# A change to a kernel

A Trainium2 kernel in raw Bass. Each change is traced through the code before it is run; then its result is given, and at the end why.

## The inputs

From the reference program:

~~~python
D_MODEL = 1024
BATCH = 1
SEQ = 512
DEPTH = 2
GRID_W = 64
CTX_LEN = 256
CHUNK = 128
A_GROUPS = 4
A_W = D_MODEL // 2
A_GROUP_DIM = A_W // A_GROUPS
B_HEAD_DIM = 64
B_W = D_MODEL // 2
B_HEADS = B_W // B_HEAD_DIM
WIN_H = 8
WIN_W = 16
MIX_IN = 2 * A_W + 3 * B_W
MIX_OUT = A_W + B_W
CONV_K = 31
CONV_W = D_MODEL
FFN = 4 * D_MODEL
N_EVEN = (DEPTH + 1) // 2
N_ODD = DEPTH // 2
EPS = 1e-6
NEG = -1e30
CHUNK_2 = 64
Q_BLOCK = 128
N_A_LAYERS = DEPTH // 2
N_B_LAYERS = DEPTH - N_A_LAYERS
HEAD_DIM = 64
FOX_HEADS = D_MODEL // HEAD_DIM
DIFF_HEADS = D_MODEL // (2 * HEAD_DIM)
DIFF_V_DIM = 2 * HEAD_DIM
D_FF = 2816
CONV_WIDTH = 3
ROPE_THETA = 10000.0
LN_EPS = 1e-5
RMS_EPS = 1e-5
DN_ALPHA = (2 * DEPTH) ** 0.25
DN_BETA = (8 * DEPTH) ** -0.25
_drawn_inputs = setup_inputs
def setup_inputs(seed=0):
    out = dict(first_inputs(seed))
    for name, value in second_inputs(seed + 1).items():
        if name != "x":
            out[name + "_2"] = value
    return out
def setup_inputs(seed=0):
    import zlib
    import numpy as np
    out = dict(_drawn_inputs(seed))
    spreads = {}
    factors = {'ctx': 83.264,
     'ln_v_g': 23.121,
     'b_sp': 10.768,
     'rpb': 64.0,
     'b_pw1': 8.0,
     'b_dw': 7.974,
     'ln_c_g': 5.343,
     'ln_c_b': 8.0,
     'b_pw2': 8.0,
     'b_lambda_2': 3.184,
     'b_subln_g_2': 83.556,
     'ffn_conv_b_2': 6.414,
     'c_ctx': 8.0}
    for name, (base, spread) in spreads.items():
        noise = np.random.default_rng([zlib.crc32(name.encode()), seed]).standard_normal(out[name].shape)
        drawn = base * np.exp(spread * noise) if base else spread * noise
        out[name] = __import__('jax').numpy.asarray(drawn.astype(out[name].dtype))
    for name, factor in factors.items():
        out[name] = (out[name] * factor).astype(out[name].dtype)
    return out
~~~

## The kernel

This version passes the check below. Parts that the changes do not touch are left out, as marked.

~~~python
import concourse.bass as bass
from concourse import mybir
from contextlib import ExitStack
F32 = mybir.dt.float32
F32R = mybir.dt.float32r
ALU = mybir.AluOpType
ACT = mybir.ActivationFunctionType
AX = mybir.AxisListType
ALPHA = (2 * 2) ** 0.25
NRAW = 4
NHL = 2
NEGV = -1e30
EPS = (1e-6, 1e-5)
VEC_LAYOUT = [
    ("c", 16), ("b_mod", 96), ("norm_g", 32), ("b_pw1", 16), ("w_dw", 248), ("b_dw", 8),
    ("ln_c_g", 8), ("ln_c_b", 8), ("b_pw2", 8), ("final_g", 8), ("subln_g", 1),
    ("fcw", 264), ("fcb", 88), ("lag", 16), ("lab", 16), ("lfg", 16), ("lfb", 16),
    ("b_f", 1), ("lam", 4), ("eps", 2),
]
VC = {}
_at = 0
for _n, _w in VEC_LAYOUT:
    VC[_n] = _at
    _at += _w
NVEC = _at
class Prog:
    def __init__(self):
        self.q = {n: [] for n in ("pe", "act", "dve", "pool", "sp")}
        self.cnt = {}
    @staticmethod
    def flat(w):
        if w is None:
            return []
        if isinstance(w, tuple) and len(w) == 2 and isinstance(w[0], str):
            return [w]
        return [y for x in w for y in Prog.flat(x)]
    def op(self, eng, sem, fn, *waits, by=1):
        waits = self.flat(waits)
        self.cnt[sem] = self.cnt.get(sem, 0) + by
        self.q[eng].append((waits, fn, sem, by))
        return (sem, self.cnt[sem])
    def pe(self, sem, steps, *waits):
        fns = [s for s in steps if s is not None]
        pending = self.flat(waits)
        for n, s in enumerate(fns):
            if isinstance(s, (tuple, list)):
                pending += self.flat(s)
                continue
            last = n == len(fns) - 1
            if last:
                return self.op("pe", sem, s, *pending)
            self.q["pe"].append((tuple(pending), s, None, 0))
            pending = []
    def steps(self, steps):
        for s in steps:
            if s is None or isinstance(s, (tuple, list)):
                self.q["pe"].append((self.flat(s), None, None, 0))
            else:
                self.q["pe"].append(((), s, None, 0))
    def done(self):
        return [(s, v) for s, v in self.cnt.items() if not s.startswith("dma")]
    def play(self, eng_name, eng, sems):
        seen = {}
        for waits, fn, sem, by in self.q[eng_name]:
            need = {}
            for s, v in waits:
                need[s] = max(v, need.get(s, 0))
            for s, v in need.items():
# ... lines 69 to 74 left out
            if sem is not None:
                ins.then_inc(sems[sem], by)
def MM(out, lhsT, rhs, start, stop, **kw):
    return lambda e: e.matmul(out, lhsT, rhs, start=start, stop=stop, **kw)
def TR(out, in_, ident):
    return lambda e: e.transpose(out, in_, ident)
def TT(out, a, b, op):
    return lambda e: e.tensor_tensor(out, a, b, op)
def TS(out, a, s1, s2, op0, op1=None):
    if op1 is None:
        return lambda e: e.tensor_scalar(out, a, s1, None, op0)
    return lambda e: e.tensor_scalar(out, a, s1, s2, op0, op1)
def STT(out, a, s, b, op0, op1):
    return lambda e: e.scalar_tensor_tensor(out=out, in0=a, scalar=s, in1=b, op0=op0, op1=op1)
def CP(out, a):
    return lambda e: e.tensor_copy(out, a)
def AC(out, a, f, **kw):
    return lambda e: e.activation(out, a, f, **kw)
def DMA(out, a):
    return lambda e: e.dma_start(out, a)
def program(nc, I, out):
    P = Prog()
    op = P.op
    ctx = ExitStack()
    with ctx:
        base = [(nc.sbuf_base + 31) // 32 * 32]
        def at(name, shape, dt, off):
            return nc.alloc_sbuf_tensor_at(name, shape, dt, offset=off)
        def grab(nbytes):
            o = base[0]
            base[0] += (nbytes + 31) // 32 * 32
            return o
        def sb(name, shape, dt=F32):
            n = 4
            for s in shape[1:]:
                n *= s
            return at(name, shape, dt, grab(n))
        RAW = [sb(f"RAW{i}", [128, 2048]) for i in range(NRAW)]
        WHI = [sb(f"WHI{i}", [128, 2048], F32R) for i in range(NHL)]
        WLO = [sb(f"WLO{i}", [128, 2048], F32R) for i in range(NHL)]
        X = sb("X", [128, 8, 512])
        HHI = sb("HHI", [128, 8, 512], F32R)
        HLO = sb("HLO", [128, 8, 512], F32R)
        gofs = grab(32768)
        qofs = grab(16384)
        GHI = at("GHI", [128, 8, 512], F32R, gofs)
        GLO = at("GLO", [128, 8, 512], F32R, gofs + 16384)
# ... lines 122 to 124 left out
        CX = at("CX", [128, 8, 256], F32, gofs)
        HCHI = at("HCHI", [128, 8, 256], F32R, gofs + 8192)
        HCLO = at("HCLO", [128, 8, 256], F32R, gofs + 16384)
        KC = at("KC", [128, 4, 256], F32, gofs + 24576)
        VCX = at("VCX", [128, 2, 512], F32, gofs + 28672)
        YP = at("YP", [128, 8, 542], F32, gofs)
        ACC = sb("ACC", [128, 2048])
        VEC = sb("VEC", [128, NVEC])
        IDT = sb("IDT", [128, 128])
        ONE = sb("ONE", [128, 128])
        SC = sb("SC", [128, 16])
        MOD = sb("MOD", [128, 96])
        MODC = sb("MODC", [128, 16])
        AB = sb("AB", [128, 64])
        SM = sb("SM", [128, 64])
        CM = sb("CM", [128, 128])
        NRM = sb("NRM", [128, 48])
        sofs = base[0]
        room = nc.sbuf_usable_end - sofs
        NT = 14
        assert room >= 16 * 2048, room
        S1, S2 = [at(f"S{i + 1}", [128, 512], F32, sofs + 2048 * (14 + i)) for i in range(2)]
        T = [at(f"T{i}", [128, 512], F32, sofs + 2048 * i) for i in range(NT)]
        PS = [ctx.enter_context(nc.psum_tensor(f"PS{i}", [128, 512], F32)) for i in range(8)]
        def V(name, i=0, p=128):
            return VEC[0:p, VC[name] + i:VC[name] + i + 1]
        def load(name, dst, src, *w):
            return op("sp", "dma_" + name, DMA(dst, src), *w, by=16)
# ... lines 153 to 155 left out
        def w_chunk(w, row0, nk, cols):
            pieces, at_ = [], 0
            for c0, n in cols:
                pieces.append((at_, n, w[row0:row0 + nk * 128, c0:c0 + n].rearrange("(k p) c -> p k c", p=128)))
                at_ += n
            chunks.append(("w", nk, at_, pieces))
        def m_chunk(l, blk, kt):
            chunks.append(("m", l, (blk, kt), I["w_mod"][l, kt * 128:(kt + 1) * 128, blk * 2048:(blk + 1) * 2048]))
        def mods(l, blk):
            return [(l, blk, kt) for kt in range(8)]
        def mix(ws, ms, end=0):
            n = 0
            for i, w in enumerate(ws):
                w_chunk(*w)
                while n < min(len(ms), (i + 1) * len(ms) // (len(ws) - end)):
                    m_chunk(*ms[n])
                    n += 1
        def cols(w, row0, nk, c0, c1):
            return [(w, row0, nk, [(c, 256)]) for c in range(c0, c1, 256)]
# ... lines 175 to 180 left out
        def ffn_ws(l):
            ws = []
            for qd in range(4):
                ws += cols(I["w_ff1"][l], 0, 8, qd * 1024, (qd + 1) * 1024)
                ws += cols(I["w_ff2"][l], qd * 1024, 8, 0, 1024)
            return ws
# ... lines 187 to 192 left out
        GRP = [(0, 8), (8, 8), (16, 6)]
        def cffn_ws(l):
            ws = []
            for g0, n in GRP:
                ws += [(I["ffn_w_in"][l], 0, 8, [(m * 128, 128), (2816 + m * 128, 128)]) for m in range(g0, g0 + n)]
                ws += cols(I["ffn_w_out"][l], g0 * 128, n, 0, 1024)
            return ws
# ... lines 200 to 205 left out
        def fetch(i, *free):
            if i >= len(chunks):
                return
            s = i % NRAW
            kind = chunks[i][0]
            if kind == "m":
                raw_tok[i] = op("sp", f"dma_raw{s}", DMA(RAW[s][:, :], chunks[i][3]), *free, by=16)
            else:
                _, nk, n, pieces = chunks[i]
                view = RAW[s][:, 0:nk * n].rearrange("p (k c) -> p k c", c=n)
                for a, m, src in pieces:
                    raw_tok[i] = op("sp", f"dma_raw{s}", DMA(view[:, :, a:a + m], src), *free, by=16)
# ... lines 218 to 226 left out
        def split(i, low="dve"):
            _, nk, n, _ = chunks[i]
            j = nsplit[0]
            nsplit[0] += 1
            s = j % NHL
            free = hl_free.get(j - NHL)
            w = nk * n
            hi = op("act", "a_whi", AC(WHI[s][:, 0:w], RAW[i % NRAW][:, 0:w], ACT.Copy), raw_tok[i], free)
            lo = op(low, "d_wlo" if low == "dve" else "g_wlo", TT(WLO[s][:, 0:w], RAW[i % NRAW][:, 0:w], WHI[s][:, 0:w], ALU.subtract), hi, raw_tok[i], free)
            hl[i] = (j, lo)
            fetch(i + NRAW, lo)
# ... lines 238 to 254 left out
        ahead = [0]
# ... lines 256 to 290 left out
        def go_on():
            run_ahead(cur[0] - 1)
        bank = {b: None for b in range(8)}
        gb = [0]
        GB = (0, 1, 2, 5, 6)
        HALF = (slice(0, 256), slice(256, 512))
        def next_bank():
            gb[0] = (gb[0] + 1) % 5
            return GB[gb[0]]
        inject = []
        def group(groups):
            for g in groups[:-1]:
                P.steps(g)
                if inject:
                    inject[0][0] -= 1
                    if inject[0][0] <= 0:
                        inject.pop(0)[1]()
            return P.pe("p_gemm", groups[-1])
        def three(o, ch, c0, M, k, x, half, last):
            hi, lo = ch[2][:, k, c0:c0 + M], ch[3][:, k, c0:c0 + M]
            xh, xl, xt = x
            if half is not None:
                sl = HALF[half]
                xh, xl = xh[:, sl], xl[:, sl]
                if isinstance(xt, list):
                    xt = xt[half]
            return [xt, MM(o, hi, xh, k == 0, False), MM(o, hi, xl, False, False), MM(o, lo, xh, False, last)]
        def feat_unit(ch, c0, M, src, N=512, half=None):
            nk = ch[0]
            b = next_bank()
            o = PS[b][0:M, 0:N if half is None else 256]
            gs = [three(o, ch, c0, M, k, src[k], half, k == nk - 1) for k in range(nk)]
            gs[0] = [ch[4], bank[b]] + gs[0]
            t = group(gs)
            hl_free[ch[5]] = t
            return b, o, t
# ... lines 327 to 394 left out
            def unit(m, half, between=None):
                b, o, t = feat_unit(ch[m // 2 - 2], m % 2 * 128, 128, src, half=half)
                if between is not None:
                    between()
                norm_feed(nm, m, half, upd(m, b, o, t, HALF[half]))
                return t
# ... lines 401 to 407 left out
            def two(k):
                norm_apply(nm, 0, k)
                norm_apply(nm, 0, k + 1)
# ... lines 411 to 433 left out
        def tile(n=512):
            i = tn[0]
            tn[0] = (i + 1) % NT
            return i, T[i][:, 0:n], tfree.get(i)
        def fence():
            d = P.done()
            for i in range(NT):
                tfree[i] = d
            return d
        pend = []
        def stat_flush():
            while pend:
                sem, steps, w, after = pend.pop(0)
                after(P.pe(sem, steps, *w))
# ... lines 448 to 457 left out
            def after(m, i=i):
                tfree[i] = m
                stat[0] = m
# ... lines 461 to 463 left out
        def rsqrt(v, y, a, tok):
            t = op("dve", "d_nrm", TS(y.bitcast(mybir.dt.int32), v.bitcast(mybir.dt.int32), -0.5, 1597463007.0,
                                      ALU.mult, ALU.add), tok)
            for _ in range(3):
                t = op("dve", "d_nrm", TT(a, y, y, ALU.mult), t)
                t = op("dve", "d_nrm", STT(a, a, -0.5, v, ALU.mult, ALU.mult), t)
                t = op("dve", "d_nrm", STT(y, a, 1.5, y, ALU.add, ALU.mult), t)
            return t
        def spread(b, c, n, tok):
            return P.pe("p_stat", [MM(PS[b][:, q * 128:(q + 1) * 128], NRM[:, c + q:c + q + 1].to_broadcast([128, 128]),
                                      IDT[:, :], True, True) for q in range(n)], tok, bank[b], t_idt)
# ... lines 475 to 501 left out
        def norm_spec(mean, ecol, A, B, halves=True, keep=True, prep=None):
            return dict(mean=mean, ecol=ecol, A=A, B=B, halves=halves, keep=keep, prep=prep, free={}, last={}, st={}, y={},
                        s={}, h=[(HHI[:, k, :], HLO[:, k, :], [None, None]) for k in range(8)])
# ... lines 505 to 558 left out
        def norm_spread(nm, half):
            b, c = (4, 7)[half], 24 * half
            js = [(4, 0)] + ([(12, 256)] if nm["mean"] else [])
            nrm_free[c] = P.pe("p_stat", [MM(PS[b][:, o + q * 128:o + (q + 1) * 128], NRM[:, c + j + q:c + j + q + 1].to_broadcast([128, 128]),
                                             IDT[:, :], True, True) for j, o in js for q in range(2)], nm["y"][half], bank[b], t_idt)
            nm["r", half] = nrm_free[c]
# ... lines 565 to 588 left out
            def low(j):
                i2, y, c, e = nm["st"][half, j]
                d = op("dve", "d_ap", TT(HLO[:, j, sl], y, HHI[:, j, sl], ALU.subtract), c, e, nm["free"][half])
                if i2 is not None:
                    tfree[i2] = d
                nm["h"][j][2][half] = d
# ... lines 595 to 604 left out
            def low(k):
                i2, y, b, c = st.pop(k)
                d = op("dve", "d_ap", TT(lo[:, k, :], y, hi[:, k, :], ALU.subtract), b, c, wfree)
                if i2 is not None:
                    tfree[i2] = d
                res.append((hi[:, k, :], lo[:, k, :], d))
# ... lines 611 to 634 left out
            def low(k):
                i2, y, c, d = st.pop(k)
                f = op("dve", "d_ap", TT(HLO[:, k, :], y, HHI[:, k, :], ALU.subtract), c, d, wfree)
                if i2 is not None:
                    tfree[i2] = f
                res.append((HHI[:, k, :], HLO[:, k, :], f))
# ... lines 641 to 663 left out
        def sum_squares(x, S, tok, N):
            a = op("act", "a_sq", AC(S[:, 0:N], x[:, 0, :], ACT.Square), tok)
            for k in range(1, 8):
                i, sq, fr = tile(N)
                t = op("act", "a_sq", AC(sq, x[:, k, :], ACT.Square), tok, fr)
                a = tfree[i] = op("dve", "d_sum", TT(S[:, 0:N], S[:, 0:N], sq, ALU.add), t, a)
            def sums():
                stat[0] = P.pe("p_stat", [MM(PS[3][:, q:q + 1], S[:, q * 128:(q + 1) * 128], ONE[:, 0:1], q == 0, True,
                                             skip_group_check=True) for q in range(N // 128)], a, t_one, bank[3])
            return sums
# ... lines 674 to 676 left out
        MB = (0, 1, 2, 5)
# ... lines 678 to 706 left out
        bank[7] = t_mc
        def scale_cols(dst, g, s):
            return STT(AB[:, dst:dst + 8], s, 1.0, g, ALU.add, ALU.mult)
# ... lines 710 to 717 left out
        def norm_ctx():
            sums()
            hc.extend(rms_apply(CX, HCHI, HCLO, lambda k: AB[:, 8 + k:9 + k], lambda k: MODC[:, k:k + 1], 256,
                                rstd(1024, 0, n=2), None, w=t_ab1))
        KT = Q1[:, 0:4, :]
        VT = Q1[:, 4:8, :]
        UT = G1[:, 0:4, :]
        GT = G1[:, 4:8, :]
        QT = G2[:, 0:4, :]
        def evac(eng, dst, b, o, t, *w, scale=None):
            if eng == "act":
                kw = {} if scale is None else dict(scale=scale)
                r = op("act", "a_ev", AC(dst, o, ACT.Copy, **kw), t, *w)
            elif scale is None:
                r = op("dve", "d_ev", CP(dst, o), t, *w)
            else:
                r = op("dve", "d_ev", TS(dst, o, scale, None, ALU.mult), t, *w)
            bank[b] = r
            return r
# ... lines 737 to 770 left out
        proj_read = last_gemm()
        d = fence()
        LNG, WSP, BSP = T[0], T[1], T[2]
# ... lines 774 to 790 left out
        for tt in range(4):
            for g in range(4):
                n_ = tt * 4 + g
                gs = GT[:, tt, g * 128:(g + 1) * 128]
                t3 = op("dve", "d_sg", TS(gs, gs, st6[:, 128 + 2 * n_:129 + 2 * n_], st6[:, 224 + n_:225 + n_], ALU.subtract, ALU.mult), t2)
        for tt in range(4):
            gn[tt] = op("dve", "d_sg", TT(GT[:, tt, :], GT[:, tt, :], LNG[:, :], ALU.mult), t3, t_lng)
        for g in range(4):
            b = next_bank()
            steps = [MM(PS[b][:, tt * 128:(tt + 1) * 128], ONE[0:1, 0:128], BSP[0:1, g * 128:(g + 1) * 128], tt == 0, False,
                        skip_group_check=True) for tt in range(4)]
            for tt in range(4):
                steps.append(gn[tt])
                steps.append(MM(PS[b][:, tt * 128:(tt + 1) * 128], GT[:, tt, g * 128:(g + 1) * 128], WSP[:, g * 128:(g + 1) * 128],
                                False, True, skip_group_check=True))
            t = P.pe("p_sg", steps, bank[b], t_bsp, t_wsp, t_one)
            ta = op("dve", "d_sg", TT(UT[:, g, :], UT[:, g, :], PS[b][:, :], ALU.mult), t)
            bank[b] = ta
            tb = op("act", "a_sg", AC(HHI[:, g, :], UT[:, g, :], ACT.Copy), ta, proj_read)
            tc = op("dve", "d_sg", TT(HLO[:, g, :], UT[:, g, :], HHI[:, g, :], ALU.subtract), tb, proj_read)
            gn["a", g] = tc
        hin = {g: (HHI[:, g, :], HLO[:, g, :], gn["a", g]) for g in range(4)}
        d = fence()
        soff = sofs
        BH = [ACC[:, 896 * i:896 * i + 896].rearrange("p (r c) -> p r c", c=64) for i in range(2)]
        LA = [at(f"LA{i}", [128, 768], F32, soff + 3072 * i) for i in range(3)]
        PTA = at("PTA", [128, 6, 512], F32, soff + 9216)
        MK = at("MK", [128, 128], F32, soff + 21504)
        SA = at("SA", [128, 24], F32, soff + 22016)
        t_mk = load("mk", MK[:, :], I["nmask"], d)
        rp = I["rpb"]
        bh_tok, bh_free = {}, {}
        def load_bh(hh):
            s = hh % 2
            for half in range(2):
                src = rp[hh, :, 1 - half:15 - half, :]
                t = load(f"bh{s}", BH[s][64 * half:64 * half + 64, :, :], src, d, bh_free.get(s))
            kp = MK[:, 0:64].unsqueeze(1).to_broadcast([128, 14, 64])
            ng_ = MK[:, 64:128].unsqueeze(1).to_broadcast([128, 14, 64])
            t = op("pool", "g_bh", TT(BH[s][:, :, :], BH[s][:, :, :], kp, ALU.mult), t, t_mk, d)
            bh_tok[hh] = op("pool", "g_bh", TT(BH[s][:, :, :], BH[s][:, :, :], ng_, ALU.add), t)
        load_bh(0)
        load_bh(1)
        l_free = {}
        items = [(hh, t) for hh in range(8) for t in range(4)]
        s_tok, m_tok, e_tok, p_tok, x_tok, pt_tok = {}, {}, {}, {}, {}, {}
        def a_scores(n):
            hh, t = items[n]
            p0 = 64 * (hh % 2)
            b0, b1 = (0, 1) if n % 2 == 0 else (2, 3)
            q = QT[p0:p0 + 64, hh // 2, t * 128:(t + 1) * 128]
            s_tok[n] = P.pe("p_at", [MM(PS[b0][:, :], q, KT[p0:p0 + 64, hh // 2, :], True, True),
                                     MM(PS[b1][:, 0:256], q, KC[p0:p0 + 64, hh // 2, :], True, True)],
                            bank[b0], bank[b1], d)
        def a_max(n):
            hh, t = items[n]
            b0, b1 = (0, 1) if n % 2 == 0 else (2, 3)
            L, c = LA[n % 3], 8 * (n % 3)
            bias = BH[hh % 2][:, 6 - 2 * t:14 - 2 * t, :]
            a = op("dve", "d_at", TT(L[:, 0:512].rearrange("p (r c) -> p r c", c=64),
                                     PS[b0][:, :].rearrange("p (r c) -> p r c", c=64), bias, ALU.add), s_tok[n], bh_tok[hh], l_free.get(n % 3))
            bank[b0] = a
            b = op("dve", "d_at", lambda e: e.tensor_reduce(SA[:, c + 1:c + 2], PS[b1][:, 0:256], AX.X, ALU.max, negate=True), s_tok[n], d)
            b_ = op("dve", "d_at", lambda e: e.tensor_reduce(SA[:, c:c + 1], L[:, 0:512], AX.X, ALU.max, negate=True), a)
            m_tok[n] = op("dve", "d_at", TT(SA[:, c + 2:c + 3], SA[:, c:c + 1], SA[:, c + 1:c + 2], ALU.min), b, b_)
            if t == 3:
                bh_free[hh % 2] = a
                if hh + 2 < 8:
                    load_bh(hh + 2)
        def a_exp(n):
            b1 = 1 if n % 2 == 0 else 3
            L, c = LA[n % 3], 8 * (n % 3)
            e1 = op("act", "a_at", AC(L[:, 0:512], L[:, 0:512], ACT.Exp, bias=SA[:, c + 2:c + 3], accum_out=SA[:, c + 3:c + 4]), m_tok[n])
            e2 = op("act", "a_at", AC(L[:, 512:768], PS[b1][:, 0:256], ACT.Exp, bias=SA[:, c + 2:c + 3], accum_out=SA[:, c + 4:c + 5]), m_tok[n])
            bank[b1] = e2
            e_tok[n] = [e1, e2]
        def a_norm(n):
            L, c = LA[n % 3], 8 * (n % 3)
            f = op("dve", "d_at", TT(SA[:, c + 5:c + 6], SA[:, c + 3:c + 4], SA[:, c + 4:c + 5], ALU.add), e_tok[n])
            g_ = op("dve", "d_at", lambda e: e.reciprocal(SA[:, c + 6:c + 7], SA[:, c + 5:c + 6]), f)
            p_tok[n] = op("dve", "d_at", TS(L[:, :], L[:, :], SA[:, c + 6:c + 7], None, ALU.mult), g_)
        pta_free = [None]
        def a_trans(n):
            L = LA[n % 3]
            x = P.pe("p_tr", [TR(PS[4][:, j * 128:(j + 1) * 128], L[:, j * 128:(j + 1) * 128], IDT[:, :]) for j in range(4)],
                     p_tok[n], bank[4], t_idt)
            y = P.pe("p_tr", [TR(PS[5][:, j * 128:(j + 1) * 128], L[:, (4 + j) * 128:(5 + j) * 128], IDT[:, :]) for j in range(2)],
                     bank[5])
            l_free[n % 3] = y
            x_tok[n] = [x, y]
        def a_put(n):
            t = items[n][1]
            x, y = x_tok[n]
            v = op("act", "a_at", AC(PTA[:, 0:4, t * 128:(t + 1) * 128], PS[4][:, :].rearrange("p (j q) -> p j q", j=4), ACT.Copy), x, pta_free[0])
            w = op("act", "a_at", AC(PTA[:, 4:6, t * 128:(t + 1) * 128], PS[5][:, 0:256].rearrange("p (j q) -> p j q", j=2), ACT.Copy), y, pta_free[0])
            bank[4], bank[5] = v, w
            pt_tok[n] = [v, w]
        def split_to_h(k, b, src, t, res, wfree):
            x = op("act", "a_at", AC(HHI[:, k, :], src, ACT.Copy), t, wfree)
            y = op("dve", "d_at", TT(HLO[:, k, :], src, HHI[:, k, :], ALU.subtract), x, t, wfree)
            if b is not None:
                bank[b] = y
            res[k] = (HHI[:, k, :], HLO[:, k, :], y)
            return y
        def a_pv(hh):
            p0 = 64 * (hh % 2)
            o = PS[6][p0:p0 + 64, :]
            steps = []
            for j in range(6):
                v = VT[:, j, hh * 64:hh * 64 + 64] if j < 4 else VCX[:, j - 4, hh * 64:hh * 64 + 64]
                steps.append(MM(o, v, PTA[:, j, :], j == 0, j == 5))
            x = P.pe("p_pv", steps, bank[6] if hh % 2 == 0 else None, [pt_tok[hh * 4 + t] for t in range(4)])
            pta_free[0] = x
            if hh % 2:
                split_to_h(4 + hh // 2, 6, PS[6][:, :], x, hin, proj_read)
        def pipeline(n, scores, mx, ex, norm, trans, put, pv, per=4):
            later = {}
            scores(0)
            for i in range(n + 8):
                if i + 1 < n:
                    scores(i + 1)
                if i >= 2 and i - 2 < n and (i - 2) % per == per - 1:
                    for k, f in enumerate(pv((i - 2) // per) or []):
                        later.setdefault(i + k, []).append(f)
                if i < n:
                    mx(i)
                    ex(i)
                if 0 <= i - 1 < n:
                    norm(i - 1)
                    trans(i - 1)
                    put(i - 1)
                for f in later.get(i, []):
                    f()
        pipeline(32, a_scores, a_max, a_exp, a_norm, a_trans, a_put, a_pv)
        acc_tok[0] = fence()
        def mcol(l, which):
            return lambda m: MOD[:, 48 * l + 8 * which + m:48 * l + 8 * which + m + 1]
        def add_gated(gate, *w):
            def upd(m, b, o, t, sl):
                bank[b] = op("dve", "d_x", STT(X[:, m, sl], o, gate(m), X[:, m, sl], ALU.mult, ALU.add), t, w)
                return bank[b]
            return upd
        def spec_mod(l, which, sh, s):
            def prep():
                c = 48 * l + 8 * s
                return op("dve", "d_ab", scale_cols(16, VEC[:, ng + 16 * l + 8 * which:ng + 16 * l + 8 * which + 8],
                                                    MOD[:, c:c + 8]), [mod_done[l, b] for b in range(3)], ("a_ap", P.cnt["a_ap"]))
            return norm_spec(False, 0, lambda k: AB[:, 16 + k:17 + k], mcol(l, sh), keep=False, prep=prep)
        src = [hin[k] for k in range(8)]
        nm = spec_mod(0, 1, 3, 4)
        tail(units(2, src, False), src, add_gated(mcol(0, 2), mod_done[0, 1], mod_done[0, 2]), nm)
        def ffn(l, nm, after):
            h = nm["h"]
            for qd in range(4):
                g = []
                gfree = last_gemm()
                for m, b, o, t in units(4, h, nm if qd == 0 else False):
                    i, z, fr = tile()
                    a = op("act", "a_ev", AC(z, o, ACT.Copy), t, fr)
                    bank[b] = a
                    i2, y, fr2 = tile()
# ... lines 952 to 969 left out
        CO = Q1
        wd = VC["w_dw"]
        NV = 5
        T7 = 24
        DGA = ACC[:, :].rearrange("p (j c) -> p j c", c=128)
        DGB = at("DGB", [128, 15, 128], F32, gofs + 17344)
        DGC = at("DGC", [128, 15, 128], F32, gofs + 25024)
# ... lines 977 to 981 left out
        def tap(m, j, w=None):
            c = VEC[:, wd + m * 31 + j:wd + m * 31 + j + 1]
            if j == 0:
                cv[m] = op("dve", "d_cv", TS(CO[:, m, :], YP[:, m, 0:512], c, V("b_dw", m), ALU.mult, ALU.add), y_t[m], h_read)
            else:
                cv[m] = op("dve", "d_cv", STT(CO[:, m, :], YP[:, m, j:j + 512], c, CO[:, m, :], ALU.mult, ALU.add), cv[m])
        def some(n):
            for _ in range(n):
                other = [x for x in taps if x[0] != last_tile[0]]
                if taps:
                    x = (other or taps)[0]
                    taps.remove(x)
                    last_tile[0] = x[0]
                    tap(*x)
        def some_diags(n):
            for _ in range(n):
                if dq:
                    m, j, D, a_, j0 = dq.pop(0)
                    dg_tok[m, j0] = op("act", "a_dg", AC(D[:, a_, :], IDT[:, :], ACT.Copy,
                                                         scale=VEC[:, wd + m * 31 + j:wd + m * 31 + j + 1]), pads, acc_tok[0])
# ... lines 1002 to 1004 left out
        def glu(m, b0, o0, t0, b1, o1, t1):
            i, sg, fr = tile()
            a = op("act", "a_ev", AC(sg, o1, ACT.Sigmoid, bias=V("b_pw1", 8 + m)), t1, fr)
            bank[b1] = a
            y = op("dve", "d_ff", STT(YP[:, m, 15:527], o0, V("b_pw1", m), sg, ALU.add, ALU.mult), a, t0, t_p0, t_p1)
            bank[b0] = y
            tfree[i] = y
            y_t[m] = y
            if m < NV or m == 7:
                taps.extend((m, j) for j in range(31 if m < NV else T7))
# ... lines 1015 to 1051 left out
        def feed_cv(m):
            feed(m, CO[:, m, :], cv[m], mean=True, first=fed[0] == 0)
            stat_flush()
            fed[0] += 1
# ... lines 1056 to 1066 left out
        def upd(m, b, o, t, sl):
            i, z, fr = tile(sl.stop - sl.start)
            a = op("act", "a_ev", AC(z, o, ACT.Identity, scale=mcol(1, 2)(m), bias=AB[:, 24 + m:25 + m]), t, fr, t_gb)
            bank[b] = a
            tfree[i] = op("dve", "d_x", TT(X[:, m, sl], X[:, m, sl], z, ALU.add), a)
            return tfree[i]
# ... lines 1073 to 1079 left out
        LF, CT = T[0], T[1]
        CKB = [T[2], T[3]]
        LB = [T[4], T[5], T[6]]
        PTB = at("PTB", [128, 4, 512], F32, sofs + 7 * 2048)
        CQ = at("CQ", [128, 64], F32, sofs + 11 * 2048)
        SB = at("SB", [128, 24], F32, sofs + 11 * 2048 + 256)
        b, o, t = q4[0]
        f0 = op("dve", "d_f", TS(LF[0:16, :], o, V("b_f", 0, 16), None, ALU.add), t, d)
        bank[b] = f0
# ... lines 1089 to 1098 left out
        bank[b] = f9
        def qk_tiles(dst, src, scale, w, nch=4):
            for m, *x in units(nch, src, False):
                evac("act" if m % 2 else "dve", dst[:, m, :], *x, w, scale=scale)
        def v_tiles(dst, src, w):
            for cc in range(4):
                ch = take()
                for tt in range(4):
                    evac("act" if tt % 2 else "dve", dst[:, tt, cc * 256:(cc + 1) * 256], *tok_unit(ch, src, tt), w)
        for m in range(2):
            evac("act", G1[:, m, :], *q4[1 + m], d, scale=0.125)
        qk_tiles(G1[:, 2:8, :], h, 0.125, d, 3)
        qk_tiles(G2, h, None, d)
        QV = at("QV", [128, 4, 1024], F32, qofs)
        v_tiles(QV, h, d)
        proj_read = last_gemm()
        d = [fence(), f9]
        hin2 = {}
        items = [(hh, t) for hh in range(16) for t in range(4)]
        ck_tok, ck_free = {}, {}
        def ckb(hh):
            s = hh % 2
            m = P.pe("p_ck", [MM(PS[7][:, :], IDT[0:16, hh:hh + 1].to_broadcast([16, 128]), CT[0:16, :], True, True)], bank[7], f7, d)
            bank[7] = ck_tok[hh] = op("act", "a_ck", AC(CKB[s][:, :], PS[7][:, :], ACT.Copy), m, ck_free.get(s), d)
        ckb(0)
        l_free = {}
        s_tok, m_tok, e_tok, p_tok, x_tok, pt_tok = {}, {}, {}, {}, {}, {}
        PTBS = [PTB, ACC[:, :].rearrange("p (j q) -> p j q", j=4)]
        pt_free = {}
        def b_scores(n):
            hh, t = items[n]
            if t == 1 and hh + 1 < 16:
                ckb(hh + 1)
            p0 = 64 * (hh % 2)
            b = n % 3
            nk = (t + 1) * 128
            s_tok[n] = P.pe("p_at", [MM(PS[b][:, 0:nk], G1[p0:p0 + 64, hh // 2, t * 128:(t + 1) * 128],
                                        G2[p0:p0 + 64, hh // 2, 0:nk], True, True)], bank[b], d)
        def b_max(n):
            hh, t = items[n]
            b, c, L = n % 3, 8 * (n % 3), LB[n % 3]
            nk = (t + 1) * 128
            a = op("dve", "d_at", STT(L[:, 0:nk], PS[b][:, 0:nk], CQ[:, 16 * t + hh:16 * t + hh + 1], CKB[hh % 2][:, 0:nk],
                                      ALU.add, ALU.subtract), s_tok[n], ck_tok[hh], l_free.get(n % 3), d)
            bank[b] = a
            if t == 3:
                ck_free[hh % 2] = a
            a = op("dve", "d_at", TT(L[:, nk - 128:nk], L[:, nk - 128:nk], CM[:, :], ALU.add), a, t_cm)
            m_tok[n] = op("dve", "d_at", lambda e: e.tensor_reduce(SB[:, c:c + 1], L[:, 0:nk], AX.X, ALU.max, negate=True), a)
        def b_exp(n):
            c, L, nk = 8 * (n % 3), LB[n % 3], (items[n][1] + 1) * 128
            e_tok[n] = op("act", "a_at", AC(L[:, 0:nk], L[:, 0:nk], ACT.Exp, bias=SB[:, c:c + 1], accum_out=SB[:, c + 1:c + 2]), m_tok[n])
        def b_norm(n):
            c, L, nk = 8 * (n % 3), LB[n % 3], (items[n][1] + 1) * 128
            r = op("dve", "d_at", lambda e: e.reciprocal(SB[:, c + 2:c + 3], SB[:, c + 1:c + 2]), e_tok[n])
            p_tok[n] = op("dve", "d_at", TS(L[:, 0:nk], L[:, 0:nk], SB[:, c + 2:c + 3], None, ALU.mult), r)
        def tri_trans(L, n):
            t = items[n][1]
            b = 4 + n % 2
            x_tok[n] = P.pe("p_tr", [TR(PS[b][:, j * 128:(j + 1) * 128], L[:, j * 128:(j + 1) * 128], IDT[:, :]) for j in range(t + 1)],
                            p_tok[n], bank[b], t_idt)
            return x_tok[n]
        def tri_put(PTs, n):
            hh, t = items[n]
            b = 4 + n % 2
            s = PS[b][:, 0:(t + 1) * 128].rearrange("p (j q) -> p j q", q=128)
            pt_tok[n] = bank[b] = op("act", "a_at", AC(PTs[hh % 2][:, 0:t + 1, t * 128:(t + 1) * 128], s, ACT.Copy),
                                     x_tok[n], pt_free.get(hh % 2), d)
        def b_trans(n):
            l_free[n % 3] = tri_trans(LB[n % 3], n)
        def b_put(n):
            tri_put(PTBS, n)
        def b_pv(hh):
            p0 = 64 * (hh % 2)
            PT = PTBS[hh % 2]
            steps = [MM(PS[6][p0:p0 + 64, j * 128:512], QV[:, j, hh * 64:hh * 64 + 64], PT[:, j, j * 128:512], j == 0, j == 3)
                     for j in range(4)]
            x = P.pe("p_pv", steps, bank[6] if hh % 2 == 0 else None, [pt_tok[hh * 4 + t] for t in range(4)])
            pt_free[hh % 2] = x
            if hh % 2:
                split_to_h(hh // 2, 6, PS[6][:, :], x, hin2, proj_read)
        pipeline(64, b_scores, b_max, b_exp, b_norm, b_trans, b_put, b_pv)
        fence()
        def add_alpha(al):
            def upd(m, b, o, t, sl):
                bank[b] = op("dve", "d_x", STT(X[:, m, sl], X[:, m, sl], al, o, ALU.mult, ALU.add), t, ("d_ap", P.cnt["d_ap"]))
                return bank[b]
            return upd
        def spec_ln(gname, bname, l, halves=True):
            return norm_spec(True, 1, lambda k: V(gname, 8 * l + k), lambda k: V(bname, 8 * l + k), halves=halves)
        def cffn(l, nm, after):
            h = nm["h"]
            for gi, (g0, n) in enumerate(GRP):
                g = []
                gfree = last_gemm()
                pairs = units(n, h, nm if gi == 0 else False)
                for mm in range(n):
                    m = g0 + mm
                    res = []
                    for u in range(2):
# ... lines 1199 to 1201 left out
                        bc = VC["fcb"] + l * 44 + f
                        i, y, fr = tile()
                        ev = op("act", "a_ev", AC(y, o, ACT.Copy), t, fr)
                        bank[b] = ev
                        i2, z, fr2 = tile()
# ... lines 1207 to 1234 left out
        RC, RS = T[NT], T[NT + 1]
        t_rc = load("rc", RC[:, :], I["ropec"], d)
        t_rs = load("rs", RS[:, :], I["ropes"], d)
        def rope_tiles(dst, src, scale, w, lead=False):
            for m, b, o, t in units(4, src, lead):
                    i, sw, fr = tile()
                    i2, m1, fr2 = tile()
                    for qd in range(4):
                        s = qd ^ 1
                        x = op("act", "a_ev", AC(sw[32 * qd:32 * qd + 32, :], o[32 * s:32 * s + 32, :], ACT.Copy, scale=scale), t, fr)
                    y = op("dve", "d_ff", STT(m1, o, scale, RC[:, :], ALU.mult, ALU.mult), x, fr2, t_rc)
                    bank[b] = y
                    z = op("dve", "d_ff", TT(sw, sw, RS[:, :], ALU.mult), x, t_rs)
                    v = op("dve", "d_ff", TT(dst[:, m, :], sw, m1, ALU.add), z, y, w)
                    tfree[i] = tfree[i2] = v
# ... lines 1250 to 1252 left out
        proj_read = last_gemm()
# ... lines 1254 to 1257 left out
        bank[7] = p4
# ... lines 1259 to 1261 left out
        LAM = SM[:, 21:22]
        SGC = SM[:, 22:23]
        d = [fence(), p7]
        NT = NT_all
        LC = [T[0], T[1], T[2], T[3], T[4], T[5]]
        PTC = [at("PTC", [128, 4, 512], F32, sofs + 6 * 2048), ACC[:, :].rearrange("p (j q) -> p j q", j=4)]
        OS, OQ = T[10], T[11]
        SD = at("SD", [128, 48], F32, sofs + 12 * 2048)
        items = [(hh, t) for hh in range(8) for t in range(4)]
        hin3 = {}
        l_free = {}
        s_tok, m_tok, e_tok, p_tok, x_tok, pt_tok = {}, {}, {}, {}, {}, {}
        pt_free = {}
        def c_scores(n):
            hh, t = items[n]
            p0 = 64 * (hh % 2)
            nk = (t + 1) * 128
            for j in range(2):
                b = 2 * (n % 2) + j
                tl = 4 * j + hh // 2
                s_tok[n, j] = P.pe("p_at", [MM(PS[b][:, 0:nk], G1[p0:p0 + 64, tl, t * 128:(t + 1) * 128],
                                               G2[p0:p0 + 64, tl, 0:nk], True, True)], bank[b], d)
        def c_max(n):
            hh, t = items[n]
            nk, c = (t + 1) * 128, 16 * (n % 3)
            m_tok[n] = []
            ms = [op("dve", "d_at", lambda e, b=2 * (n % 2) + j: e.memset(PS[b][0:64, nk - 64:nk], NEGV), s_tok[n, j]) for j in range(2)]
            for j in range(2):
                m_tok[n].append(op("dve", "d_at", lambda e, b=2 * (n % 2) + j, j=j: e.tensor_reduce(
                    SD[:, c + j:c + j + 1], PS[b][:, 0:nk], AX.X, ALU.max, negate=True), ms[j], s_tok[n, j], d, l_free.get(n % 3)))
        def c_exp(n):
            nk, c = (items[n][1] + 1) * 128, 16 * (n % 3)
            e_tok[n] = []
            for j in range(2):
                b = 2 * (n % 2) + j
                bank[b] = op("act", "a_at", AC(LC[(n % 3) * 2 + j][:, 0:nk], PS[b][:, 0:nk], ACT.Exp, bias=SD[:, c + j:c + j + 1],
                                               accum_out=SD[:, c + 2 + j:c + 3 + j]), m_tok[n][j], l_free.get(n % 3), d)
                e_tok[n].append(bank[b])
        def c_norm(n):
            nk, c = (items[n][1] + 1) * 128, 16 * (n % 3)
            L0, L1 = LC[(n % 3) * 2], LC[(n % 3) * 2 + 1]
            r = op("dve", "d_at", lambda e: e.reciprocal(SD[:, c + 4:c + 6], SD[:, c + 2:c + 4]), e_tok[n])
            r2 = op("dve", "d_at", TS(SD[:, c + 6:c + 7], SD[:, c + 5:c + 6], LAM, None, ALU.mult), r)
            z = op("dve", "d_at", TS(L1[:, 0:nk], L1[:, 0:nk], SD[:, c + 6:c + 7], None, ALU.mult), r2)
            p_tok[n] = op("dve", "d_at", STT(L0[:, 0:nk], L0[:, 0:nk], SD[:, c + 4:c + 5], L1[:, 0:nk], ALU.mult, ALU.subtract), z)
        def c_trans(n):
            l_free[n % 3] = tri_trans(LC[(n % 3) * 2], n)
        def c_put(n):
            tri_put(PTC, n)
        os_free = [None]
        def c_pv(hh):
            PT = PTC[hh % 2]
            steps = [MM(PS[6][:, j * 128:512], QV[:, j, hh * 128:hh * 128 + 128], PT[:, j, j * 128:512], j == 0, j == 3)
                     for j in range(4)]
            x = P.pe("p_pv", steps, bank[6], [pt_tok[hh * 4 + t] for t in range(4)])
            pt_free[hh % 2] = x
            st_ = {}
            def squares():
                a = op("dve", "d_at", CP(OS[:, :], PS[6][:, :]), x, os_free[0], d)
                b = op("act", "a_at", AC(OQ[:, :], OS[:, :], ACT.Square), a, st_free[0], d)
                bank[6] = a
                st_["a"] = a
                st_["m"] = st_free[0] = P.pe("p_ck", [MM(PS[7][:, q:q + 1], OQ[:, q * 128:(q + 1) * 128], ONE[:, 0:1], True, True)
                                                      for q in range(4)], b, bank[7])
            def scale():
                st_["r"] = rstd(128, 1, src=PS[7], tok=st_["m"], rb=7)
            def apply():
                o = op("dve", "d_at", STT(OS[:, :], OS[:, :], SGC, PS[7][:, :], ALU.mult, ALU.mult), st_["r"], st_["a"])
                bank[7] = o
                os_free[0] = split_to_h(hh, None, OS[:, :], o, hin3, proj_read)
            return [squares, scale, apply]
        st_free = [None]
        pipeline(32, c_scores, c_max, c_exp, c_norm, c_trans, c_put, c_pv)
        fence()
        src = [hin3[k] for k in range(8)]
        nm = spec_ln("lag", "lab", 1)
        tail(units(2, src, False), src, add_alpha(ALPHA), nm)
        nmo = spec_ln("lfg", "lfb", 1, halves=False)
        cffn(1, nm, nmo)
        outs = out.rearrange("(k p) t -> p k t", p=128)
        ends = [load("out0", outs[:, :, HALF[0]], X[:, :, HALF[0]], ("a_ap", P.cnt["a_ap"]))]
        norm_stats(nmo, 1)
# ... lines 1344 to 1350 left out
        sems = {s: ctx.enter_context(nc.semaphore(s)) for s in P.cnt}
        block = ctx.enter_context(nc.Block())
        @block.sync
        def _(e):
            P.play("sp", e, sems)
        @block.scalar
        def _(e):
            P.play("act", e, sems)
        @block.vector
        def _(e):
            P.play("dve", e, sems)
        @block.gpsimd
        def _(e):
            P.play("pool", e, sems)
        @block.tensor
        def _(e):
            P.play("pe", e, sems)
LAM_INIT = 0.8 - 0.6 * 0.7408182206817179
def kernel(**inputs):
# ... lines 1370 to 1372 left out
    A = {k: np.asarray(v) for k, v in inputs.items()}
    def col(v):
        return v.reshape(-1, 128).T
    def narrow(v):
        r = np.zeros((128, v.shape[1]), v.dtype)
        r[:v.shape[0]] = v
        return r
    f32 = np.float32
    parts = {
# ... lines 1382 to 1395 left out
        "eps": np.tile(np.array([[1e-6, 1e-5]], f32), (128, 1)),
# ... lines 1397 to 1425 left out
    I = {k[3:]: nc.dram_tensor(k, v.shape, mybir.dt.from_np(v.dtype), kind="ExternalInput").ap() for k, v in arrays.items()}
    out = nc.dram_tensor("out_0", (1024, 512), F32, kind="ExternalOutput").ap()
# ... lines 1428 to 1431 left out
~~~

## The check

Each version is built for the chip and then run in the instruction-level simulator with its race detector on. The run must end, and the outputs must be finite and agree with the reference within bounds. A version can fail by a data race, a semaphore race, a deadlock, NaN or inf, wrong values, a read of memory that it has not written, or a refusal by the build. The simulator fills memory that was never written with NaN and refuses most reads of bytes that still belong to an earlier tile.

## Change 1, to the kernel above

~~~diff
--- before.py
+++ after.py
@@ -814,7 +814,7 @@
         soff = sofs
         BH = [ACC[:, 896 * i:896 * i + 896].rearrange("p (r c) -> p r c", c=64) for i in range(2)]
         LA = [at(f"LA{i}", [128, 768], F32, soff + 3072 * i) for i in range(3)]
-        PTA = at("PTA", [128, 6, 512], F32, soff + 9216)
+        PTAS = [at(f"PTA{i}", [128, 6, 512], F32, soff + (9216, 22144)[i]) for i in range(2)]
         MK = at("MK", [128, 128], F32, soff + 21504)
         SA = at("SA", [128, 24], F32, soff + 22016)
         t_mk = load("mk", MK[:, :], I["nmask"], d)
@@ -869,7 +869,7 @@
             f = op("dve", "d_at", TT(SA[:, c + 5:c + 6], SA[:, c + 3:c + 4], SA[:, c + 4:c + 5], ALU.add), e_tok[n])
             g_ = op("dve", "d_at", lambda e: e.reciprocal(SA[:, c + 6:c + 7], SA[:, c + 5:c + 6]), f)
             p_tok[n] = op("dve", "d_at", TS(L[:, :], L[:, :], SA[:, c + 6:c + 7], None, ALU.mult), g_)
-        pta_free = [None]
+        pta_free = {}
         def a_trans(n):
             L = LA[n % 3]
             x = P.pe("p_tr", [TR(PS[4][:, j * 128:(j + 1) * 128], L[:, j * 128:(j + 1) * 128], IDT[:, :]) for j in range(4)],
@@ -879,10 +879,11 @@
             l_free[n % 3] = y
             x_tok[n] = [x, y]
         def a_put(n):
-            t = items[n][1]
+            hh, t = items[n]
             x, y = x_tok[n]
-            v = op("act", "a_at", AC(PTA[:, 0:4, t * 128:(t + 1) * 128], PS[4][:, :].rearrange("p (j q) -> p j q", j=4), ACT.Copy), x, pta_free[0])
-            w = op("act", "a_at", AC(PTA[:, 4:6, t * 128:(t + 1) * 128], PS[5][:, 0:256].rearrange("p (j q) -> p j q", j=2), ACT.Copy), y, pta_free[0])
+            PTA, fr = PTAS[hh % 2], pta_free.get(hh % 2)
+            v = op("act", "a_at", AC(PTA[:, 0:4, t * 128:(t + 1) * 128], PS[4][:, :].rearrange("p (j q) -> p j q", j=4), ACT.Copy), x, fr)
+            w = op("act", "a_at", AC(PTA[:, 4:6, t * 128:(t + 1) * 128], PS[5][:, 0:256].rearrange("p (j q) -> p j q", j=2), ACT.Copy), y, fr)
             bank[4], bank[5] = v, w
             pt_tok[n] = [v, w]
         def split_to_h(k, b, src, t, res, wfree):
@@ -894,24 +895,32 @@
             return y
         def a_pv(hh):
             p0 = 64 * (hh % 2)
-            o = PS[6][p0:p0 + 64, :]
+            bo = (6, 7)[hh // 2 % 2]
+            PTA = PTAS[hh % 2]
             steps = []
             for j in range(6):
                 v = VT[:, j, hh * 64:hh * 64 + 64] if j < 4 else VCX[:, j - 4, hh * 64:hh * 64 + 64]
-                steps.append(MM(o, v, PTA[:, j, :], j == 0, j == 5))
-            x = P.pe("p_pv", steps, bank[6] if hh % 2 == 0 else None, [pt_tok[hh * 4 + t] for t in range(4)])
-            pta_free[0] = x
-            if hh % 2:
-                split_to_h(4 + hh // 2, 6, PS[6][:, :], x, hin, proj_read)
-        def pipeline(n, scores, mx, ex, norm, trans, put, pv, per=4):
-            later = {}
-            scores(0)
-            for i in range(n + 8):
-                if i + 1 < n:
-                    scores(i + 1)
+                steps.append(MM(PS[bo][p0:p0 + 64, :], v, PTA[:, j, :], j == 0, j == 5))
+            def done(x):
+                pta_free[hh % 2] = x
+            def out_():
+                split_to_h(4 + hh // 2, bo, PS[bo][:, :], pta_free[1], hin, proj_read)
+            gs = [steps[0:2], steps[2:3], steps[3:5], steps[5:6]]
+            return (spaced(gs, lambda: [bank[bo] if hh % 2 == 0 else None] + [pt_tok[hh * 4 + t] for t in range(4)], done),
+                    [(3, out_)] if hh % 2 else [])
+        def pipeline(n, scores, mx, ex, norm, trans, put, pv, ahead, per=4):
+            pe_later, later = {}, {}
+            for i in range(ahead):
+                scores(i)
+            for i in range(n + 12):
+                if i + ahead < n:
+                    scores(i + ahead)
                 if i >= 2 and i - 2 < n and (i - 2) % per == per - 1:
-                    for k, f in enumerate(pv((i - 2) // per) or []):
-                        later.setdefault(i + k, []).append(f)
+                    for l, fs in zip((pe_later, later), pv((i - 2) // per)):
+                        for k, f in fs:
+                            l.setdefault(i + k, []).append(f)
+                for f in pe_later.get(i, []):
+                    f()
                 if i < n:
                     mx(i)
                     ex(i)
@@ -921,7 +930,17 @@
                     put(i - 1)
                 for f in later.get(i, []):
                     f()
-        pipeline(32, a_scores, a_max, a_exp, a_norm, a_trans, a_put, a_pv)
+        def spaced(steps, waits, done):
+            fs = []
+            for k, g in enumerate(steps):
+                if k == 0:
+                    g = [waits()] + g
+                if k < len(steps) - 1:
+                    fs.append((k, lambda g=g: P.steps(g)))
+                else:
+                    fs.append((k, lambda g=g: done(P.pe("p_pv", g))))
+            return fs
+        pipeline(32, a_scores, a_max, a_exp, a_norm, a_trans, a_put, a_pv, 1)
         acc_tok[0] = fence()
         def mcol(l, which):
             return lambda m: MOD[:, 48 * l + 8 * which + m:48 * l + 8 * which + m + 1]
@@ -1127,7 +1146,7 @@
         pt_free = {}
         def b_scores(n):
             hh, t = items[n]
-            if t == 1 and hh + 1 < 16:
+            if t == 3 and hh + 1 < 16:
                 ckb(hh + 1)
             p0 = 64 * (hh % 2)
             b = n % 3
@@ -1170,14 +1189,17 @@
             tri_put(PTBS, n)
         def b_pv(hh):
             p0 = 64 * (hh % 2)
+            bo = (6, 3)[hh // 2 % 2]
             PT = PTBS[hh % 2]
-            steps = [MM(PS[6][p0:p0 + 64, j * 128:512], QV[:, j, hh * 64:hh * 64 + 64], PT[:, j, j * 128:512], j == 0, j == 3)
+            steps = [[MM(PS[bo][p0:p0 + 64, j * 128:512], QV[:, j, hh * 64:hh * 64 + 64], PT[:, j, j * 128:512], j == 0, j == 3)]
                      for j in range(4)]
-            x = P.pe("p_pv", steps, bank[6] if hh % 2 == 0 else None, [pt_tok[hh * 4 + t] for t in range(4)])
-            pt_free[hh % 2] = x
-            if hh % 2:
-                split_to_h(hh // 2, 6, PS[6][:, :], x, hin2, proj_read)
-        pipeline(64, b_scores, b_max, b_exp, b_norm, b_trans, b_put, b_pv)
+            def done(x):
+                pt_free[hh % 2] = x
+            def out_():
+                split_to_h(hh // 2, bo, PS[bo][:, :], pt_free[1], hin2, proj_read)
+            return (spaced(steps, lambda: [bank[bo] if hh % 2 == 0 else None] + [pt_tok[hh * 4 + t] for t in range(4)], done),
+                    [(3, out_)] if hh % 2 else [])
+        pipeline(64, b_scores, b_max, b_exp, b_norm, b_trans, b_put, b_pv, 2)
         fence()
         def add_alpha(al):
             def upd(m, b, o, t, sl):
@@ -1311,13 +1333,13 @@
         os_free = [None]
         def c_pv(hh):
             PT = PTC[hh % 2]
-            steps = [MM(PS[6][:, j * 128:512], QV[:, j, hh * 128:hh * 128 + 128], PT[:, j, j * 128:512], j == 0, j == 3)
+            steps = [[MM(PS[6][:, j * 128:512], QV[:, j, hh * 128:hh * 128 + 128], PT[:, j, j * 128:512], j == 0, j == 3)]
                      for j in range(4)]
-            x = P.pe("p_pv", steps, bank[6], [pt_tok[hh * 4 + t] for t in range(4)])
-            pt_free[hh % 2] = x
             st_ = {}
+            def done(x):
+                pt_free[hh % 2] = st_["x"] = x
             def squares():
-                a = op("dve", "d_at", CP(OS[:, :], PS[6][:, :]), x, os_free[0], d)
+                a = op("dve", "d_at", CP(OS[:, :], PS[6][:, :]), st_["x"], os_free[0], d)
                 b = op("act", "a_at", AC(OQ[:, :], OS[:, :], ACT.Square), a, st_free[0], d)
                 bank[6] = a
                 st_["a"] = a
@@ -1329,9 +1351,10 @@
                 o = op("dve", "d_at", STT(OS[:, :], OS[:, :], SGC, PS[7][:, :], ALU.mult, ALU.mult), st_["r"], st_["a"])
                 bank[7] = o
                 os_free[0] = split_to_h(hh, None, OS[:, :], o, hin3, proj_read)
-            return [squares, scale, apply]
+            return (spaced(steps, lambda: [bank[6]] + [pt_tok[hh * 4 + t] for t in range(4)], done),
+                    [(3, squares), (4, scale), (5, apply)])
         st_free = [None]
-        pipeline(32, c_scores, c_max, c_exp, c_norm, c_trans, c_put, c_pv)
+        pipeline(32, c_scores, c_max, c_exp, c_norm, c_trans, c_put, c_pv, 1)
         fence()
         src = [hin3[k] for k in range(8)]
         nm = spec_ln("lag", "lab", 1)
~~~

### Trace

1. The hunks, in order.
   - `PTA` becomes `PTAS[0]` and `PTAS[1]` at `soff + 9216` and `soff + 22144`.
   - `pta_free` becomes a dictionary by head parity, and `a_put` selects a buffer by `hh % 2`.
   - `a_pv` alternates PSUM banks 6 and 7 per head pair and returns four PE groups plus a deferred `out_`.
   - `pipeline` gains `ahead`, `pe_later` and a range of `n + 12`. `spaced` is new.
   - In `b_scores`, `ckb(hh + 1)` moves from t == 1 to t == 3.
   - `b_pv` alternates banks 6 and 3, and the b pipeline runs with `ahead` 2.
   - `c_pv` is split into four groups, with `squares`, `scale` and `apply` at offsets 3, 4 and 5.

2. Space. One `PTA` is 6*512*4 = 12288 bytes per partition.
   - `PTAS[0]` covers 9216..21504, `MK` 21504..22016, `SA` 22016..22112 and `PTAS[1]` 22144..34432. None of them overlap.
   - The grabs total RAW 32768, WHI and WLO 32768, X/HHI/HLO 49152, G 32768, Q 16384 and ACC 8192, which is 172032.
   - `VEC_LAYOUT` sums to 872 columns, or 3488 bytes. IDT 512, ONE 512, SC 64, MOD 384, MODC 64, AB 256, SM 256, CM 512 and NRM 192 bring the small part to 6240.
   - The printed total is 178272. The Trainium skill's SBUF page gives about 208 KiB (212992) usable after the descriptor scratch. That leaves 34720 minus what the starting base takes beyond the scratch, against 34432 needed.
   - It fits if the base takes at most about 288 bytes beyond the scratch. The base is not printed, and the assert only demands 32768. No printed line shows an overflow, so this stays a narrow residual risk.

3. Who else owns bytes 22144..34432? They are T[10] (its upper part) to T[13], S1 and S2, plus 1664 bytes past the last tile; later phases also place the end of PTB, CQ, SB and SD there.
   - Earlier engine work there is covered by `d = fence()`, which holds every non-DMA count. `a_scores` waits on `d`, and each put follows scores, max, exp, norm and transpose by tokens.
   - The visible tiles loaded by DMA before this phase are LNG, WSP and BSP in T[0..2], outside the range and already consumed.
   - Could a later statistic write S1 or S2 while head 7 is being read? The output projection needs `hin[7]`. Its token waits for the copy that waits for head 7's `p_pv`, and X updates follow that gemm. `norm_feed` and `feed` are partly left out, but statistics on an updated X come after that token. T tiles are protected by the closing `fence()`.

4. Trips of the a pipeline. Put(3) is emitted in iteration 4.
   - At i = 5, (5-2)%4 == 3 gives `pv(0)`. Its groups run at i = 5, 6, 7 and 8, so `pta_free[0]` is set at 8.
   - Put(8), the first for head 2 and the next user of buffer 0, is emitted at i = 9 and reads the fresh token.
   - Head 1 is called at i = 9 and finishes at 12; put(12) is at 13. The last, head 7, is called at 33 and ends at 36, inside range(44).
   - Each head's four puts fill all six rows of all four column blocks, so nothing unwritten is read.

5. Does `out_` read the right token? It is registered at offset 3. `pe_later` is drained earlier in the same iteration, so `done` has just stored head hh's token in `pta_free[1]`. The next odd head overwrites that entry four iterations later. `bo` and `hh` are local to each `a_pv` call.

6. `spaced` closures. `g=g` binds each group. `waits()` is evaluated at the call, when all four `pt_tok` entries exist. `P.steps` takes a list element as a wait and a function as an instruction, the form `group` already uses; part of `play` is left out. The last group carries the `p_pv` increment. The Trainium skill's TensorE page says matmuls complete in program order, so this increment also covers the earlier groups' reads and writes.

7. Accumulation groups left open across iterations. Between the groups, PE issues scores to banks 0..3 and transposes to 4 and 5, while PV holds 6 or 7.
   - Does the odd head's start clear the even head's bits? The Trainium skill's PSUM page confines the clearing to bank × written quadrants. The even head writes partitions 0-63 and the odd one 64-127, and the even head has finished accumulating anyway.
   - Head pairs run one after another, so no second group is open in these quadrants.

8. Bank 7 in the a phase. Head 2, at i = 13, waits on `bank[7]`; older uses are also ordered by `d`, which PE has waited on in the scores. Head 4 returns to bank 6 at i = 21, and the split of heads 0/1 was emitted at i = 12, setting `bank[6] = y`. Head 6 reaches bank 7 at i = 29, after the split at 20. `y` waits for the ACT read `x`, so both readers are finished. ACT and DVE do not read the bank together, since `y` waits on `x`. After the phase, `norm_spread` waits on `bank[7]`.

9. b scores with `ahead` 2. Scores 0 and 1 are emitted first, and iteration i emits scores(i+2) into bank (i+2)%3 = (i-1)%3. The previous reader, `b_max(i-1)`, was emitted one iteration earlier and stored `bank[b]`. At i = 0, scores(2) takes unused bank 2. At i = 61 scores(63) takes bank 0, freed by max(60). LB slots remain tied to max(n+3) after transpose(n).

10. Does looking further ahead break CKB? Scores(4hh+3) is emitted at i = 4hh+1. `ckb(hh+1)` reuses the slot of head hh-1, whose last max was at i = 4hh-1 and set `ck_free`. The old t == 1 would now fall at i = 4hh-1 before that max; the new condition closes it. `ck_tok[hh+1]` exists before max(4hh+4).

11. b PV. Bank 3 is outside n%3 and outside transposes 4/5 and `ckb` bank 7. Older users of bank 3 are before `d`. Heads 14/15 use bank 3; their split stores `bank[3]`, and the projection gemm must wait for `hin2[7]` before later PE statistics. Head 15 is called at i = 65 and ends at 68, below 76. `pt_free` has the same 4hh+8 versus 4hh+9 relation.

12. c PV. Groups run at 4hh+5..4hh+8, `squares` at 4hh+8 after `done`, `scale` at 4hh+9 and `apply` at 4hh+10. The next head's call at 4hh+9 sees `bank[6] = a`. The next `squares`, at 4hh+12, sees `os_free` and `bank[7]` from `apply`. The last `apply` is at 38, below 44. `rstd` is left out; its order relative to `squares` and `apply` is kept.

13. Deadlock? Every new wait names a token already emitted: splits at least one iteration back and puts from iteration 4hh+4. No forward edge appears on PE, ACT or DVE. Python scope also holds: `spaced` is defined before the first `pipeline` call, and the parameter `ahead` shadows the outer list only locally.

14. Forecast: no fault follows from the printed lines. The riskiest access is `PTAS[1]`, ending 34432 bytes past `sofs`, which the byte sum of step 2 fits for a small base. The riskiest ordering is CKB under `ahead` 2, closed by `if t == 3` with `ck_free.get(s)`. A pass is expected.

Verdict before the run: it passes the check (chance of passing: 86 in 100).

### Result

The version passed the check.

## Why change 1 passed

A near version failed with a data race:

~~~text
RaceCondition: Single-core race (core 0)
WRITE(T2_86) without proper synchronization with prior op READ(T2_86) which is DVE instruction #1259, but this WRITE is only synchronized with DVE instructions through #1258.
Prior Instruction I-6540 : DVE TensorScalarPtr wait:S[p_tr]>=65 out=[dt.float32@T4_88_set:[[512, 128], [1, 512]]] in=[dt.float32@PS0_set:[[512, 128], [1, 512]], dt.float32@CQ_108_set+48:[[64, 128], [1, 1]], dt.float32@T2_86_set:[[512, 128], [1, 512]]] op0=AluOpType.add reverse0=False op1=AluOpType.subtract reverse1=False apply_transpose=False is_tensor_scalar_addr=False is_scalar_tensor_tensor=True is_tensor_tensor_scan=False negate_second_output=False  update:S[d_at]++1
[cut]
~~~

From that version to this one:

~~~diff
--- before.py
+++ after.py
@@ -1147,5 +1147,5 @@
         def b_scores(n):
             hh, t = items[n]
-            if t == 1 and hh + 1 < 16:
+            if t == 3 and hh + 1 < 16:
                 ckb(hh + 1)
             p0 = 64 * (hh % 2)
~~~

With `ahead` 2, `b_scores(n)` is recorded in iteration n-2, ahead of that iteration's `mx(i)`. `ckb(hh + 1)` overwrites the `CKB` slot of head hh-1, and `ck_free.get(s)` returns whatever token is stored when the call is recorded. Head hh-1 stores its token in `b_max(4hh-1)`, at i = 4hh-1. Scores(4hh+3) is recorded at i = 4hh+1, so `if t == 3 and hh + 1 < 16:` finds the right token. This ordering rule comes from the code.

With `t == 1` the call falls at i = 4hh-1, before that max. For hh = 1, `ckb(2)` is recorded at i = 3 and `ck_free.get(0)` is still None. The message fits. The prior instruction reads `CQ` at +48 and spans 512 columns, so t = 3 and hh = 0, which is n = 3; it also reads `PS0` and writes `T4`, which is `LB[0]`. `T2_86` is `CKB[0]`. The writer, not named, is likely the ACT copy of `ckb(2)`. It is ordered only through DVE #1258, one short of #1259.

In the starting kernel `t == 1` was safe because scores ran one item ahead: scores(4hh+1) was recorded at i = 4hh, after max(4hh-1).

On a chip. No chip run of this version is shown, and a pass in the simulator leaves that open.

The trace in hindsight. Step 10 decided it: it derived both i = 4hh+1 for the new call and i = 4hh-1 for the old one, and the near run confirms the second. One sentence of step 5 is false. Step 5 says the next odd head overwrites the entry "four iterations later"; odd heads are two apart, so it is eight (head 1 stores at i = 12, head 3 at i = 20). The conclusion there stands. Step 2's sums recount correctly, and the pass settles its open doubt: the build accepts a range ending 34432 bytes past `sofs`. Steps 3, 6 and 12 leaned partly on left-out lines of `norm_feed` and `feed`, `play`, and `rstd`.

To carry over. When a software pipeline issues one stage further ahead, recompute for every buffer refill inside that stage the iteration in which it is recorded, and check that the last reader's token has been stored by then.
